# A change to a kernel

A Trainium2 kernel in raw Bass. Each change is traced through the code before it is run; then its result is given, and at the end why.

## The inputs

From the reference program:

~~~python
D_MODEL = 1024
BATCH = 1
SEQ = 256
DEPTH = 2
CHUNK = 64
POOL_WIDTH = D_MODEL // 2
POOL_WINDOWS = (2, 4, 8, 16)
N_POOL_GROUPS = len(POOL_WINDOWS)
POOL_GROUP = POOL_WIDTH // N_POOL_GROUPS
SB_WIDTH = D_MODEL - POOL_WIDTH
SB_HEAD_DIM = 64
SB_HEADS = SB_WIDTH // SB_HEAD_DIM
Q_BLOCK = 128
IN_WIDTH = POOL_WIDTH + 3 * SB_WIDTH
D_FF = 2816
N_EXPERTS = 8
TOP_K = 2
EXPERT_FF = 2816
MOE_BLOCK = 256
N_DENSE = (DEPTH + 1) // 2
N_MOE = DEPTH // 2
DN_ALPHA = (2 * DEPTH) ** 0.25
DN_BETA = (8 * DEPTH) ** -0.25
LN_EPS = 1e-5
HG_HEADS = 4
HG_KDIM = 128
HG_VDIM = 128
HG_CHUNK = 64
ATT_GROUPS = ((128, 1), (512, 4), (2048, 16))
N_GROUPS = 3
ATT_HEADS = 4
ATT_DIM = 128
ROPE_THETA = 500000.0
ROPE_DIM = ATT_DIM // 4
D_FF_2 = 4 * D_MODEL
EPS = 1e-6
HG_QK_W = HG_HEADS * HG_KDIM
HG_V_W = HG_HEADS * HG_VDIM
ATT_W = ATT_HEADS * ATT_DIM
ATT_QKV_W = 3 * N_GROUPS * ATT_W
SPLITS = (HG_QK_W, HG_QK_W, HG_V_W, HG_V_W, ATT_QKV_W, D_MODEL, D_MODEL)
def setup_inputs(seed=0):
    out = dict(first_inputs(seed))
    for name, value in second_inputs(seed + 1).items():
        if name != "x":
            out[name + "_2"] = value
    return out
def setup_inputs(seed=0):
    import zlib
    import numpy as np
    out = dict(_drawn_inputs(seed))
    spreads = {}
    factors = {'norm1_g_2': 5.761, 'hg_lower_bounds_2': 3.783, 'hg_norm_g_2': 7.642}
    for name, (base, spread) in spreads.items():
        noise = np.random.default_rng([zlib.crc32(name.encode()), seed]).standard_normal(out[name].shape)
        drawn = base * np.exp(spread * noise) if base else spread * noise
        out[name] = __import__('jax').numpy.asarray(drawn.astype(out[name].dtype))
    for name, factor in factors.items():
        out[name] = (out[name] * factor).astype(out[name].dtype)
    return out
~~~

## The kernel

This version passes the check below. Parts that the changes do not touch are left out, as marked.

~~~python
from contextlib import ExitStack, contextmanager
import numpy as np
import concourse.bass as bass
from concourse import mybir
F32 = mybir.dt.float32
F32R = mybir.dt.float32r
I8 = mybir.dt.int8
I32 = mybir.dt.int32
ALU = mybir.AluOpType
ACT = mybir.ActivationFunctionType
AX = mybir.AxisListType.X
P = 128
D = 1024
S = 256
TT = S // P
KT = D // P
DEPTH = 2
ALPHA = (2 * DEPTH) ** 0.25
# ... lines 19 to 24 left out
FF = 2816
FT = FF // P
E = 8
# ... lines 28 to 43 left out
PAIRS = 4
# ... lines 45 to 49 left out
N_FFN = 2 * FT + FT
N_EXPERT = 2 * FT + FT
N_LAYER = 2 * len(LAYER_COLS) + 8 + KT + NT2 + NT2
# ... lines 53 to 92 left out
def flat(ap):
    return ap.rearrange("p a s -> p (a s)")
class Own:
    def __init__(self, sem):
        self.sem, self.n = sem, 0
    def up(self):
        self.n += 1
        return self.n
class Sides:
    def __init__(self):
        self.running = []
    def add(self, first, steps):
# ... lines 105 to 127 left out
def expert_loads(wg, wu, wd):
    g, u = (w.rearrange("(k p) n -> p k n", p=P) for w in (wg, wu))
    loads = []
    for j in range(FT // 2):
# ... lines 132 to 134 left out
    return loads + row_loads(wd, FT)
# ... lines 136 to 138 left out
def all_loads(A):
    loads = mixer_loads(A, 0)
    wg, wu = (A[n][0].rearrange("(k p) n -> p k n", p=P) for n in ("ffn_wg", "ffn_wu"))
    for j in range(FT // 2):
        loads += column_loads(wg, [j]) + column_loads(wu, [j])
    loads += row_loads(A["ffn_wd"][0], FT) + mixer_loads(A, 1)
    for e in range(E):
        loads += expert_loads(A["moe_wg"][0, e], A["moe_wu"][0, e], A["moe_wd"][0, e])
    for layer in range(DEPTH):
# ... lines 148 to 155 left out
AT_MOE = 2 * N_MIXER + N_FFN
AT_LAYER = (AT_MOE + E * N_EXPERT, AT_MOE + E * N_EXPERT + N_LAYER)
N_PIECES = AT_LAYER[1] + N_LAYER
# ... lines 159 to 165 left out
        self.cast, self.used = k.sem(name + "cast"), k.sem(name + "used")
# ... lines 167 to 176 left out
class Chip:
    def __init__(self, nc, A, const_at, ctx):
        self.nc, self.A, self.const_at, self.ctx = nc, A, const_at, ctx
        self.sems = {}
# ... lines 181 to 186 stand in the diff
        self.tables = self.sb("tables", 64)
        self.second_const = self.sb("second_const", A["const_second"].shape[1])
        self.hg_levels = self.sb("hg_levels", A["const_levels"].shape[1], I8).rearrange(
            "p (l s) -> p l s", l=len(HG_LEVELS) + 1)
        self.lbs = self.sb("lbs", 48)
        self.banks = [ctx.enter_context(nc.psum_tensor(f"bank{i}", [P, 512], F32))[:, :] for i in range(8)]
        self.own_dve, self.own_act = Own(self.sem("own_dve")), Own(self.sem("own_act"))
        self.own_pool = Own(self.sem("own_pool"))
        self.weights = Stream(self, "", self.sb, all_loads(A), RAW, PAIRS)
        self.used = self.weights.used
# ... lines 197 to 199 left out
    def sb(self, name, n, dt=F32):
        return self.ctx.enter_context(self.nc.sbuf_tensor(name, [P, n], dt))[:, :]
    def sem(self, name):
        if name not in self.sems:
            self.sems[name] = self.ctx.enter_context(self.nc.semaphore(name))
        return self.sems[name]
# ... lines 206 to 218 left out
        self.neg_ge, self.neg_ones, self.before = fc("neg_ge"), fc("neg_ones"), fc("before")
# ... lines 220 to 222 left out
    def area(self, name):
        with ExitStack() as stack:
            def take(what, n, a=None, b=None, dt=F32):
                v = stack.enter_context(self.nc.sbuf_tensor(f"{name}_{what}", [P, n], dt))[:, :]
                if b is not None:
                    return v.rearrange("p (a b c) -> p a b c", a=a, b=b)
                return v if a is None else v.rearrange("p (a b) -> p a b", a=a)
            yield take
def sync_weights(k, st, upto):
    q = k.nc.sync
    while st.next_load <= min(upto, st.pieces - 1) // 2:
        i = st.next_load
        before = i - len(st.raw)
# ... lines 236 to 239 left out
        for rows, cols, src in load.parts:
            q.dma_start(raw[:, rows, cols], src).then_inc(st.landed[i % len(st.raw)], 16)
        st.next_load += 1
def scalar_casts(k, st, upto):
    q = k.nc.scalar
    while st.next_cast <= min(upto, st.pieces - 1):
        n = st.next_cast
        raw, high, _ = st.views(n)
        if n % 2 == 0:
            q.wait_ge(st.landed[n // 2 % len(st.raw)], st.landed_count(n // 2))
        if n >= len(st.high):
            q.wait_ge(st.used, n - len(st.high) + 1)
        q.copy(high, raw).then_inc(st.cast, 1)
        st.next_cast += 1
def vector_lows(k, st, upto):
    q = k.nc.vector
    while st.next_low <= min(upto, st.pieces - 1):
        n = st.next_low
        raw, high, low = st.views(n)
        q.wait_ge(st.cast, n + 1)
        q.tensor_tensor(low, raw, high.bitcast(F32), ALU.subtract).then_inc(st.low_made, 1)
        st.next_low += 1
# ... lines 262 to 296 left out
def tensor_transposes(k, src, ready):
    T = k.nc.tensor
    ident = k.shared_const("ident")
    for t in range(TT):
        T.wait_ge(*ready[t])
        for g in range(2):
            for i in range(4):
                mm = T.transpose(k.banks[2 * t + g][:, i * P:(i + 1) * P],
                                 src[:, t, (4 * g + i) * P:(4 * g + i + 1) * P], ident)
# ... lines 306 to 308 left out
    base = 4 * k.transposed
# ... lines 310 to 316 left out
    base = 4 * k.transposed
# ... lines 318 to 325 left out
def scalar_root(k, src, dst):
# ... lines 327 to 329 left out
    q.activation(dst, src, ACT.Sqrt).then_inc(k.sem("root"), 1)
def scalar_root_ahead(k):
    k.nc.scalar.activation(k.stats[:, 56:57], k.shared_const("ones")[:, 0:1], ACT.Sqrt)
def vector_root(k, v, r):
    V, own = k.nc.vector, k.own_dve
# ... lines 335 to 338 left out
    V.wait_ge(own.sem, own.up())
    V.scalar_tensor_tensor(out=step, in0=r, scalar=v, in1=r, op0=ALU.mult, op1=ALU.mult).then_inc(own.sem, 1)
    V.wait_ge(own.sem, own.up())
    V.tensor_scalar(step, step, -0.5, 1.5, ALU.mult, ALU.add).then_inc(own.sem, 1)
    V.wait_ge(own.sem, own.up())
    V.tensor_tensor(r, r, step, ALU.mult).then_inc(own.sem, 1)
    V.wait_ge(own.sem, own.up())
def norm_columns(k, t):
# ... lines 347 to 364 stand in the diff
    V.scalar_tensor_tensor(out=h[:, t, :], in0=h[:, t, :], scalar=rstd, in1=gains[:, 1, :],
                           op0=ALU.mult, op1=ALU.add).then_inc(k.sem("normed"), 1)
def scalar_layer_norm(k, t):
    _, _, rstd, var = norm_columns(k, t)
    scalar_root(k, var, rstd)
def vector_residual(k, first_bank, t, ready):
    V, own, h = k.nc.vector, k.own_dve, k.h
    V.wait_ge(*ready)
    for half in range(2):
        cols = h[:, t, half * 512:(half + 1) * 512]
        V.scalar_tensor_tensor(out=cols, in0=cols, scalar=ALPHA, in1=k.banks[first_bank + 2 * t + half],
                               op0=ALU.mult, op1=ALU.add).then_inc(own.sem, 1)
        n = own.up()
    V.wait_ge(own.sem, n)
def vector_residual_norm(k, first_bank, end, gains_ready):
    k.halves += 1
    vector_residual(k, first_bank, 0, (k.sem("half_done"), k.halves))
    vector_layer_norm(k, 0, gains_ready)
    vector_residual(k, first_bank, 1, (k.used, end))
    vector_layer_norm(k, 1, gains_ready)
def scalar_residual_norm(k, end):
    scalar_root_ahead(k)
    scalar_layer_norm(k, 0)
    scalar_casts(k, k.weights, end + PAIRS - 1)
# ... lines 389 to 394 stand in the diff
    k.nc.scalar.dma_start(k.gains[:, 1, :], b.partition_broadcast(P)).then_inc(k.sem("loaded_gains"), 16)
class MixerArea:
    def __init__(self, take):
        self.uT, self.qT, self.kT = (take(n, 4 * S, 4) for n in ("u", "q", "k"))
# ... lines 399 to 450 left out
def scalar_stick(k, m, layer, w):
    A_, own = k.nc.scalar, k.own_act
    zb = (4, 5) if w == 0 else (6, 7)
    ex, mg = m.expo[w], m.mag[w]
    for pair in (w, w + 2):
# ... lines 456 to 458 left out
        for e in range(2):
            A_.activation(mg[:, e, :], k.banks[zb[e]][:, 0:384], ACT.Abs).then_inc(own.sem, 1)
            got = own.up()
        A_.wait_ge(own.sem, got)
        A_.activation(ex, mg, ACT.Exp, scale=-1.0).then_inc(own.sem, 1)
        A_.wait_ge(own.sem, own.up())
        A_.activation(mg, ex, ACT.Ln, bias=1.0).then_inc(k.sem(f"stick_soft{w}"), 1)
# ... lines 466 to 476 left out
def vector_stick(k, m, layer, w):
    V, own = k.nc.vector, k.own_dve
# ... lines 479 to 481 left out
    for pair in (w, w + 2):
# ... lines 483 to 486 left out
        for e in range(2):
            V.scalar_tensor_tensor(out=sp[:, e, :], in0=k.banks[zb[e]][:, 0:384], scalar=0.0, in1=mg[:, e, :],
                                   op0=ALU.max, op1=ALU.add).then_inc(own.sem, 1)
            got = own.up()
# ... lines 491 to 496 left out
        for e in range(2):
            z = k.banks[zb[e]]
            V.scalar_tensor_tensor(out=ex[:, e, 0:P], in0=z[:, 0:P], scalar=0.0, in1=k.before_bias,
                                   op0=ALU.min, op1=ALU.add)
            V.scalar_tensor_tensor(out=ex[:, e, 256:384], in0=z[:, 256:384], scalar=0.0, in1=k.before_bias,
                                   op0=ALU.min, op1=ALU.add)
# ... lines 503 to 511 left out
def gpsimd_pool(k, m, layer):
    G, own = k.nc.gpsimd, k.own_pool
    G.wait_ge(k.sem("projected"), 8 * layer + 2)
    src = m.uT
    for g, w_ in enumerate(POOL_WINDOWS):
        lag = w_ // 2
        dst = m.sums if g % 2 == 0 else m.lagged
        G.tensor_copy(dst[:, g:4, 0:lag], src[:, g:4, 0:lag]).then_inc(own.sem, 1)
        own.up()
        G.tensor_tensor(dst[:, g:4, lag:S], src[:, g:4, lag:S], src[:, g:4, 0:S - lag], ALU.add).then_inc(own.sem, 1)
        G.wait_ge(own.sem, own.up())
        src = dst
    for g in range(4):
        s_ = m.pooled(g)
        G.tensor_tensor(s_, s_, k.inv_count[:, g, :], ALU.mult).then_inc(own.sem, 1)
        G.wait_ge(own.sem, own.up())
# ... lines 528 to 541 left out
def scalar_pool(k, m, layer):
    A_ = k.nc.scalar
    for _ in range(3):
        yield
    for g in range(4):
        yield
        A_.wait_ge(k.sem("pool_mapped"), 4 * layer + g + 1)
        A_.activation(m.pooled(g), k.banks[3][:, 0:256], ACT.Copy,
                      scale=k.vec("pool_scale", layer, 4)[:, g:g + 1]).then_inc(k.sem("pool_scaled"), 1)
# ... lines 551 to 554 left out
    V = k.nc.vector
# ... lines 556 to 568 left out
def mixer_sides(pool, sticks):
    sides = Sides()
    sides.add(4, pool)
    for stick in sticks:
        sides.add(8, stick)
    return sides
def tensor_mixer(k, m, layer):
# ... lines 576 to 579 left out
    tensor_transposes(k, k.h, [norm_ready(k, t) for t in range(TT)])
    for c, (name, j, _) in enumerate(MIXER_COLS):
# ... lines 582 to 601 left out
def scalar_mixer(k, m, layer):
    A_, base = k.nc.scalar, AT_MIXER[layer]
# ... lines 604 to 610 left out
    for c, (name, j, _) in enumerate(MIXER_COLS):
        for half in range(2):
            i = 2 * c + half
            scalar_casts(k, k.weights, base + i + PAIRS - 1)
            sides.at(i)
        A_.wait_ge(k.used, base + 2 * c + 2)
        src = tile2(k.banks[c % 3])
        if name == "v":
            A_.copy(m.v[:, :, j * 256:(j + 1) * 256], src).then_inc(k.sem("projected"), 1)
        else:
            dst = {"u": m.uT, "q": m.qT, "k": m.kT}[name][:, 2 * j:2 * j + 2, :]
            A_.activation(dst, src, ACT.Copy, scale=0.125 if name == "q" else 1.0).then_inc(k.sem("projected"), 1)
        if layer == 1 and c == 1:
            scalar_lower_bounds(k)
    for i in range(16, 16 + KT - TAIL):
        scalar_casts(k, k.weights, base + i + PAIRS - 1)
# ... lines 627 to 630 left out
def vector_mixer(k, m, layer):
    base = AT_MIXER[layer]
    sides = mixer_sides(vector_pool(k, m, layer), [vector_stick(k, m, layer, w) for w in range(2)])
    vector_transposes(k)
    for i in range(16 + KT - TAIL):
        vector_lows(k, k.weights, base + i + PAIRS - 1)
# ... lines 637 to 639 left out
    vector_lows(k, k.weights, base + N_MIXER)
    sides.finish()
    vector_residual_norm(k, 0, base + N_MIXER, (k.sem("loaded_gains"), 32 * (2 * layer + 1)))
# ... lines 643 to 647 left out
def vector_lower_bounds(k):
    V, own = k.nc.vector, k.own_dve
# ... lines 650 to 655 left out
    V.scalar_tensor_tensor(out=k.lbs[:, 4:8], in0=x_, scalar=0.0, in1=l_, op0=ALU.min, op1=ALU.subtract).then_inc(
        own.sem, 1)
    V.wait_ge(own.sem, own.up())
    V.tensor_tensor(k.lbs[:, 12:16], k.lbs[:, 4:8], x_, ALU.subtract).then_inc(own.sem, 1)
    V.wait_ge(own.sem, own.up())
def scalar_lower_bounds(k):
    A_, own = k.nc.scalar, k.own_act
# ... lines 663 to 665 left out
    A_.wait_ge(own.sem, own.up())
    A_.activation(l_, n_, ACT.Exp, scale=-1.0).then_inc(own.sem, 1)
    A_.wait_ge(own.sem, own.up())
    A_.activation(l_, l_, ACT.Ln, bias=1.0).then_inc(k.sem("bounds_soft"), 1)
class FfnArea:
    def __init__(self, take):
        self.levels_in = take("levels_in", (len(HG_LEVELS) + 1) * P)
        self.hid = [take(n, FT * S, FT, dt=F32R) for n in ("hid_high", "hid_low")]
        self.gate = [take(f"gate{i}", 512, 2) for i in range(2)]
def tensor_ffn(k, m):
    T = k.nc.tensor
    tensor_transposes(k, k.h, [norm_ready(k, t) for t in range(TT)])
    for j in range(FT // 2):
        for which in range(2):
# ... lines 680 to 686 left out
    for i in range(FT - TAIL):
        piece = tensor_piece(k, k.weights)
        T.wait_ge(k.sem("hid_low"), i // 2 + 1)
        for t in range(TT):
            mm = row_product(k, piece, m.hid, i, t, FT, 4)
        mm.then_inc(k.used, 1)
    tensor_tail(k, m.hid, FT, 4, lambda i: (k.sem("hid_low"), i // 2 + 1))
def scalar_ffn(k, m):
    A_, base = k.nc.scalar, AT_FFN
    A_.wait_ge(*norm_ready(k, 1))
# ... lines 697 to 700 left out
    for j in range(FT // 2):
        at = base + 4 * j
        scalar_casts(k, k.weights, at + PAIRS - 1)
        scalar_casts(k, k.weights, at + PAIRS)
# ... lines 705 to 707 left out
        A_.activation(m.gate[j % 2], tile2(k.banks[2 * (j % 2)]), ACT.Silu).then_inc(k.sem("gate_out"), 1)
        scalar_casts(k, k.weights, at + PAIRS + 1)
        scalar_casts(k, k.weights, at + PAIRS + 2)
        A_.wait_ge(k.sem("gated"), j + 1)
        A_.copy(m.hid[0][:, 2 * j:2 * j + 2, :], m.gate[j % 2]).then_inc(k.sem("hid_high"), 1)
    for i in range(FT - TAIL):
        scalar_casts(k, k.weights, base + 2 * FT + i + PAIRS - 1)
    scalar_casts(k, k.weights, base + N_FFN)
    scalar_residual_norm(k, base + N_FFN)
def vector_ffn(k, m):
    V, base = k.nc.vector, AT_FFN
    vector_transposes(k)
    for j in range(FT // 2):
        at = base + 4 * j
        vector_lows(k, k.weights, at + PAIRS + 2)
        V.wait_ge(k.used, at + 4)
        V.wait_ge(k.sem("gate_out"), j + 1)
        V.tensor_tensor(m.gate[j % 2], tile2(k.banks[2 * (j % 2) + 1]), m.gate[j % 2], ALU.mult).then_inc(
            k.sem("gated"), 1)
        V.wait_ge(k.sem("hid_high"), j + 1)
        V.tensor_tensor(m.hid[1][:, 2 * j:2 * j + 2, :], m.gate[j % 2], m.hid[0][:, 2 * j:2 * j + 2, :].bitcast(F32),
                        ALU.subtract).then_inc(k.sem("hid_low"), 1)
    for i in range(FT - TAIL):
        vector_lows(k, k.weights, base + 2 * FT + i + PAIRS - 1)
    vector_lows(k, k.weights, base + N_FFN)
    vector_residual_norm(k, 4, base + N_FFN, (k.sem("loaded_gains"), 32 * 2))
# ... lines 734 to 737 left out
class MoeArea:
    def __init__(self, take):
# ... lines 740 to 743 left out
        self.r.update({n: take(n, TT * (E + 1), TT) for n in ("sel", "gate")})
        self.mx = take("mx", 8)
        self.base = take("base", 2 * TT * (E + 1), 2, TT)
# ... lines 747 to 749 left out
        self.y = [take(f"y{i}", D) for i in range(2)]
        self.hidT = [take(n, FT * SLOTS, FT, dt=F32R) for n in ("hidT_high", "hidT_low")]
        self.gate_s, self.hid_s = [take(f"gate_s{i}", 256) for i in range(2)], [take(f"hid_s{i}", 256) for i in range(2)]
        self.total = take("total", TT * D, TT)
def tensor_route(k, m):
    T = k.nc.tensor
    ident, ones = k.shared_const("ident"), k.shared_const("ones")
    tensor_transposes(k, k.h, [norm_ready(k, t) for t in range(TT)])
    T.wait_ge(*x_ready(k, 1))
    T.wait_ge(k.sem("router_low"), 1)
    for i in range(KT):
        for v in k.x:
            mm = T.matmul(k.banks[4][0:2 * E, 0:S], m.router_split[:, i, :], v[:, i, :],
                          start=(i == 0 and v is k.x[0]), stop=(i == KT - 1 and v is k.x[1]))
# ... lines 764 to 770 left out
    bank, sel = k.banks[5], m.r["sel"]
    T.matmul(bank[:, 0:E], k.upto, sel[:, 0, 0:E], start=True, stop=True)
    T.matmul(bank[:, E:2 * E], k.upto, sel[:, 1, 0:E], start=True, stop=False)
    T.matmul(bank[:, E:2 * E], ones, sel[:, 0, 0:E], start=False, stop=True)
    T.matmul(bank[:, 2 * E:3 * E], ones, sel[:, 0, 0:E], start=True, stop=False)
    T.matmul(bank[:, 2 * E:3 * E], ones, sel[:, 1, 0:E], start=False, stop=True).then_inc(k.sem("ranked"), 1)
def scalar_route(k, m):
    A_ = k.nc.scalar
# ... lines 779 to 789 stand in the diff
    V, own, r, mx = k.nc.vector, k.own_dve, m.r, m.mx
    ones = k.shared_const("ones")
    def in_turn(inst):
        inst.then_inc(own.sem, 1)
        V.wait_ge(own.sem, own.up())
    def bc(col):
        return col.unsqueeze(2).to_broadcast((P, TT, E))
    def choose(source, sel, col):
        in_turn(V.tensor_reduce(mx[:, col:col + 2], source, AX, ALU.max))
        in_turn(V.tensor_tensor(r["t0"], source, bc(mx[:, col:col + 2]), ALU.is_equal))
        for t in range(TT):
            in_turn(V.tensor_tensor_scan(r["t1"][:, t, :], ones[:, 0:E], r["t0"][:, t, :], 0.0, ALU.mult, ALU.add))
        in_turn(V.tensor_scalar(r["t1"], r["t1"], 1.0, None, ALU.is_equal))
        in_turn(V.tensor_tensor(sel, r["t0"], r["t1"], ALU.mult))
# ... lines 804 to 807 left out
    vector_lows(k, k.weights, AT_MOE + 1)
# ... lines 809 to 811 left out
    in_turn(V.tensor_tensor(r["logits"], r["logits"], parts[:, :, 1, :], ALU.add))
    choose(r["logits"], r["first"], 0)
    in_turn(V.scalar_tensor_tensor(out=r["rest"], in0=r["first"], scalar=-3.0e38, in1=r["logits"],
                                   op0=ALU.mult, op1=ALU.add))
    choose(r["rest"], r["second"], 2)
    V.tensor_tensor(mx[:, 4:6], mx[:, 2:4], mx[:, 0:2], ALU.subtract).then_inc(k.sem("second_apart"), 1)
    V.wait_ge(k.sem("second_share"), 1)
    in_turn(V.tensor_scalar(mx[:, 6:8], mx[:, 4:6], 1.0, None, ALU.add))
    in_turn(V.reciprocal(mx[:, 6:8], mx[:, 6:8]))
# ... lines 821 to 827 stand in the diff
    vector_lows(k, k.weights, AT_MOE + 2)
    V.wait_ge(k.sem("ranked"), 1)
    ranks = k.banks[5][:, 0:2 * E].rearrange("p (t e) -> p t e", t=TT)
    in_turn(V.tensor_scalar(m.base[:, 0, :, 0:E], ranks, -1.0, None, ALU.add))
# ... lines 832 to 838 stand in the diff
    ones = k.shared_const("ones")
    table, table_i = k.tables[:, 0:32], k.tables[:, 32:64].bitcast(I32)
    over, order, hit = table[:, 0:8], table[:, 8:16], table[:, 24:32]
    def in_turn(inst):
        inst.then_inc(own.sem, 1)
        V.wait_ge(own.sem, own.up())
    in_turn(V.tensor_scalar(over, k.banks[5][:, 2 * E:3 * E], float(SLOTS), None, ALU.is_gt))
    in_turn(V.tensor_tensor_scan(order, ones[:, 0:E], over, 0.0, ALU.mult, ALU.add))
    for j in range(OVER):
# ... lines 848 to 851 left out
        in_turn(V.tensor_reduce(table[:, 16 + j:17 + j], hit, AX, ALU.add))
    in_turn(V.tensor_copy(table[:, 19:20], table[:, 20:21]))
    in_turn(V.tensor_scalar(table[:, 20:23], table[:, 20:23], -float(E), float(E), ALU.mult, ALU.add))
    in_turn(V.tensor_tensor(table[:, 20:23], table[:, 20:23], table[:, 16:19], ALU.add))
# ... lines 856 to 858 left out
        self.st, self.n, self.column, self.block, self.over = st, n, column, block, over
        self.xs, self.y, self.pickT = m.xs[n % 2], m.y[n % 2], m.pickT[n % 2]
        self.base = N_EXPERT * (n - E) if over else AT_MOE + N_EXPERT * n
def vector_gather(k, m, u):
    V, n = k.nc.vector, u.n
    if n:
        V.wait_ge(k.sem("pickT_turned"), n)
    for t in range(TT):
        V.tensor_scalar(m.pick[:, t, :], k.iota, m.base[:, u.block, t, u.column], m.r["sel"][:, t, u.column],
                        ALU.is_equal, ALU.mult).then_inc(k.sem("picked"), 1)
    V.wait_ge(k.sem("picked"), 2 * n + 2)
    for t in range(TT):
        V.tensor_scalar(m.pickg[:, t, :], m.pick[:, t, :], m.r["gate"][:, t, u.column], None, ALU.mult).then_inc(
# ... lines 872 to 911 left out
    A_, n = k.nc.scalar, u.n
# ... lines 913 to 923 left out
def tensor_scatter(k, m, u):
# ... lines 925 to 927 left out
    for i in range(4):
        t, half = divmod(i, 2)
        if i == 0:
            ahead = n + 1 < E
            T.wait_ge(k.sem("pickT_made"), n + 2 if ahead else n + 1)
        elif i == 1:
            T.wait_ge(k.sem("xs_low"), 2 * (n + 2 if ahead else n + 1))
# ... lines 935 to 939 left out
    yield
def vector_scatter(k, m, u):
    V, n = k.nc.vector, u.n
    for i in range(4):
# ... lines 944 to 949 stand in the diff
def no_scatter():
    for _ in range(5):
        yield
# ... lines 953 to 958 stand in the diff
    def turn(j):
        bank = k.banks[2 + j % 2]
        T.wait_ge(k.sem("expert_gated"), 11 * n + j + 1)
        if j >= 2:
            T.wait_ge(k.sem("hidT_low"), 11 * n + j - 1)
        for i in range(2):
            mm = T.transpose(bank[:, i * P:(i + 1) * P], m.hid_s[j % 2][:, i * P:(i + 1) * P], ident)
        mm.then_inc(k.sem("hid_turned"), 1)
    for j in range(FT // 2):
        for part in range(4):
# ... lines 969 to 975 left out
                mm = three(T, k.banks[j % 2], [v[:, i, :] for v in u.xs], [v[:, kk, :] for v in piece],
                           start=(i == 0), stop=(i == KT - 1))
            mm.then_inc(st.used, 1)
            if part % 2:
# ... lines 980 to 987 stand in the diff
        if i == 0 and n:
            T.wait_ge(k.sem("y_made_act"), n)
            T.wait_ge(k.sem("y_made_dve"), n)
        for half in range(2):
            mm = three(T, k.banks[4 + half], [v[:, i, :] for v in m.hidT],
                       [v[:, 0, half * 512:(half + 1) * 512] for v in piece], start=(i == 0), stop=(i == FT - 1))
        mm.then_inc(st.used, 1)
def scalar_expert(k, m, u, sides):
    A_, n, st = k.nc.scalar, u.n, u.st
    base = u.base
    ahead = len(st.high) - 1
    def turn(j):
        A_.wait_ge(k.sem("hid_turned"), 11 * n + j + 1)
        A_.copy(m.hidT[0][:, 2 * j:2 * j + 2, :], tile2(k.banks[2 + j % 2][:, 0:2 * P])).then_inc(
            k.sem("hidT_high"), 1)
    for j in range(FT // 2):
        for part in range(4):
            scalar_casts(k, st, base + 4 * j + part + ahead)
            if part % 2:
                sides.at(4 * j + part)
        if j:
            turn(j - 1)
        A_.wait_ge(st.used, base + 4 * j + 4)
# ... lines 1011 to 1019 stand in the diff
def vector_expert(k, m, u, sides):
    V, n, st = k.nc.vector, u.n, u.st
    base = u.base
    ahead = len(st.high) - 1
    def turn(j):
        at = (slice(None), slice(2 * j, 2 * j + 2))
        V.wait_ge(k.sem("hidT_high"), 11 * n + j + 1)
        V.tensor_tensor(m.hidT[1][at], tile2(k.banks[2 + j % 2][:, 0:2 * P]), m.hidT[0][at].bitcast(F32),
                        ALU.subtract).then_inc(k.sem("hidT_low"), 1)
    for j in range(FT // 2):
        for part in range(4):
            vector_lows(k, st, base + 4 * j + part + ahead)
            if part % 2:
                sides.at(4 * j + part)
        if j:
            turn(j - 1)
# ... lines 1036 to 1044 stand in the diff
def expert_turn(k, m, e):
    return Turn(m, k.weights, e, slice(e, e + 1), 0, False)
def expert_sides(e, scatter, gather):
    sides = Sides()
    steps = [scatter(e - 1) if e else no_scatter()]
    if e + 1 < E:
        steps.append(gather(e + 1))
    sides.add(0, in_order(*steps))
# ... lines 1053 to 1090 left out
def overflow(k, m, take):
# ... lines 1092 to 1096 left out
    with nc.If(any_over):
# ... lines 1098 to 1106 left out
        st = Stream(k, "over_", take, loads, 1, 1)
        sync_weights(k, st, st.pieces)
        for j in range(OVER):
# ... lines 1110 to 1113 left out
            tensor_expert(k, m, u, Sides())
            scalar_expert(k, m, u, Sides())
            vector_expert(k, m, u, Sides())
            for q in (tensor_scatter, vector_scatter):
                for _ in q(k, m, u):
# ... lines 1119 to 1135 stand in the diff
        self.v_att = take("v_att", TT * 1536, TT)
        with k.area(f"hg{layer}") as take:
            self.q, self.z_f, v = (take(n, W4, 4) for n in ("q", "z_f", "v"))
            self.k, self.v = self.z_f, flat(v).rearrange("p (t n) -> p t n", t=TT)
# ... lines 1140 to 1144 left out
            self.xn = work[:, 0:TT * D].rearrange("p (t d) -> p t d", t=TT)
# ... lines 1146 to 1154 left out
class MlpArea:
    def __init__(self, take):
        self.hid = [take(n, NT2 * S, NT2, dt=F32R) for n in ("hid_high", "hid_low")]
        self.xn = take("xn", TT * D, TT)
# ... lines 1159 to 1161 left out
def scalar_rms(k, t, scratch, ready):
    A_ = k.nc.scalar
    ss, rstd = rms_columns(k, t)
    A_.wait_ge(*ready)
    A_.activation(scratch, k.h[:, t, :], ACT.Square, accum_out=ss).then_inc(k.sem("squares"), 1)
    scalar_root(k, ss, rstd)
def vector_rms(k, t, dst, gain, gains_ready):
    V = k.nc.vector
    ss, rstd = rms_columns(k, t)
    k.squared += 1
    V.wait_ge(k.sem("squares"), k.squared)
    V.tensor_scalar(ss, ss, 1.0 / D, RMS_EPS, ALU.mult, ALU.add).then_inc(k.sem("variance"), 1)
    V.wait_ge(k.sem("variance"), k.inverted + 1)
    vector_root(k, ss, rstd)
    V.wait_ge(*gains_ready)
    V.scalar_tensor_tensor(out=dst, in0=k.h[:, t, :], scalar=rstd, in1=gain, op0=ALU.mult,
                           op1=ALU.mult).then_inc(k.sem("normed"), 1)
def vector_add(k, first_bank, t, ready):
    V = k.nc.vector
    V.wait_ge(*ready)
    for half in range(2):
        cols = k.h[:, t, half * 512:(half + 1) * 512]
        V.tensor_tensor(cols, cols, k.banks[first_bank + 2 * t + half], ALU.add).then_inc(k.sem("residual"), 1)
def norm_source(k, t):
    if k.residuals == 0:
        return k.sem("normed"), 2 * k.normed - 3 + t
    return k.sem("residual"), 4 * k.residuals - 2 + 2 * t
# ... lines 1189 to 1203 left out
def tensor_recurrence(k, a, layer, p):
# ... lines 1205 to 1212 left out
    elif li is not None:
# ... lines 1214 to 1244 left out
def scalar_soft(k, a, src):
    A_, own = k.nc.scalar, k.own_act
    A_.activation(a.w0, src, ACT.Abs).then_inc(own.sem, 1)
    A_.wait_ge(own.sem, own.up())
    A_.activation(a.w0, a.w0, ACT.Exp, scale=-1.0).then_inc(own.sem, 1)
    A_.wait_ge(own.sem, own.up())
    A_.activation(a.w0, a.w0, ACT.Ln, bias=1.0).then_inc(k.sem("hg_soft"), 1)
def scalar_recurrence(k, a, layer, p):
    A_, own, n = k.nc.scalar, k.own_act, layer
    li = level_at(p, AT_LEVELS)
    if p == 4:
        A_.wait_ge(*evicted(k, layer, ZF + 1))
        scalar_soft(k, a, flat(a.z_f))
    elif p == 8:
        A_.wait_ge(k.sem("hg_one_less"), n + 1)
        A_.activation(flat(a.k), a.w2, ACT.Exp).then_inc(k.sem("hg_k"), 1)
# ... lines 1261 to 1267 left out
    elif li is not None:
# ... lines 1269 to 1275 left out
    elif p == AT_HG_OUT + 4:
        A_.wait_ge(k.sem("hg_mean"), 2 * n + 2)
        A_.activation(a.w1, a.w1, ACT.Ln).then_inc(own.sem, 1)
        A_.wait_ge(own.sem, own.up())
        A_.activation(a.w1, a.w1, ACT.Exp, scale=-0.5).then_inc(k.sem("hg_root"), 1)
# ... lines 1281 to 1284 left out
def vector_recurrence(k, a, layer, p):
    V, own, n, levels = k.nc.vector, k.own_dve, layer, len(HG_LEVELS) + 1
    zf, dec4 = flat(a.z_f), as4(a.decay)
# ... lines 1288 to 1296 left out
    if p == 5:
        V.wait_ge(k.sem("hg_soft"), 2 * n + 1)
        V.scalar_tensor_tensor(out=a.w1, in0=zf, scalar=0.0, in1=a.w0, op0=ALU.min, op1=ALU.subtract).then_inc(
            own.sem, 1)
        own.up()
    elif p == 6:
        V.wait_ge(own.sem, own.n)
        V.tensor_tensor(as4(a.w1), as4(a.w1), log_rest, ALU.add).then_inc(own.sem, 1)
        own.up()
# ... lines 1306 to 1310 left out
    elif p == 9:
        V.tensor_tensor(as4(a.w1), as4(a.w1), log_lb, ALU.max).then_inc(own.sem, 1)
        own.up()
    elif p == 11:
        V.wait_ge(own.sem, own.n)
        V.wait_ge(k.sem("hg_soft"), 2 * n + 2)
        V.tensor_tensor(a.w1, a.w1, a.w0, ALU.add).then_inc(own.sem, 1)
        own.up()
    elif p in (12, 13):
        V.wait_ge(own.sem, own.n)
        for c in range(4 * (p - 12), 4 * (p - 11)):
            cols = slice(c * P, (c + 1) * P)
            V.tensor_tensor_scan(a.decay[:, cols], k.shared_const("ones"), a.w1[:, cols], 0.0, ALU.mult,
                                 ALU.add).then_inc(own.sem, 1)
            own.up()
# ... lines 1326 to 1329 left out
    elif p == 15:
# ... lines 1331 to 1334 left out
        own.up()
        V.tensor_tensor(as4(a.w1)[:, :, P:S], as4(a.w0)[:, :, P:S], a.q[:, :, P:S], ALU.mult).then_inc(
            k.sem("hg_across"), 1)
    elif relative is not None:
# ... lines 1339 to 1349 left out
    elif scaled is not None:
# ... lines 1351 to 1356 left out
        w0, w1, w2, q, kk = (v.rearrange("p (n s) -> p n s", s=2 * lv) for v in (a.w0, a.w1, a.w2, flat(a.q), flat(a.k)))
        V.tensor_tensor(w2[:, :, 0:lv], w0[:, :, 0:lv], kk[:, :, 0:lv], ALU.mult).then_inc(own.sem, 1)
        own.up()
# ... lines 1360 to 1364 left out
    elif kept is not None:
# ... lines 1366 to 1375 left out
    elif p == AT_HG_OUT + 3:
        for half in range(2):
            V.wait_ge(k.sem("hg_summed"), 2 * n + half + 1)
            V.tensor_scalar(a.w1[:, half * 512:(half + 1) * 512], k.banks[6 + half], 1.0 / P, RMS_EPS, ALU.mult,
                            ALU.add).then_inc(k.sem("hg_mean"), 1)
    elif p == AT_HG_OUT + 5:
        V.wait_ge(k.sem("hg_root"), n + 1)
        for half in range(2):
            cols = a.w1[:, half * 512:(half + 1) * 512]
            V.tensor_tensor(cols, cols, k.banks[4 + half], ALU.mult).then_inc(own.sem, 1)
            own.up()
    elif p == AT_HG_OUT + 6:
        V.wait_ge(own.sem, own.n)
        V.tensor_tensor(as4(a.w1), as4(a.w1), norm_g, ALU.mult).then_inc(own.sem, 1)
        own.up()
# ... lines 1391 to 1402 left out
    own, swapped = a.rope[which]
# ... lines 1404 to 1414 left out
def vector_rope(k, a, layer, which, step):
    V, n = k.nc.vector, 2 * layer + which
    own, swapped = (v.rearrange("p (a s) -> p a s", a=3) for v in a.rope[which])
# ... lines 1418 to 1424 left out
    else:
        V.wait_ge(k.sem("rope_scaled"), 2 * n + 2)
        V.tensor_tensor(own, own, swapped, ALU.add).then_inc(k.sem("rotated"), 1)
ROPE_STEPS = ((AT_HG_OUT, AT_HG_OUT + 1, AT_HG_OUT + 2), (AT_HG_OUT + 4, AT_HG_OUT + 4, AT_HG_OUT + 8))
def sync_layer(k, a, layer):
    base = AT_LAYER[layer]
    for which in range(2):
        sync_weights(k, k.weights, base + 2 * (QK + 6 * which + 6) + 11)
        sync_rope_in(k, a, layer, which)
    for which in range(2):
# ... lines 1435 to 1483 left out
    A_, b0 = k.nc.scalar, 2 + 3 * w
    masked, probs_T = a.masked[w], a.probs_T[w]
    first, second = masked[:, 0:384], masked[:, 384:1152]
    st = k.stats[:, 48 + 8 * w:56 + 8 * w]
# ... lines 1488 to 1492 left out
        A_.activation(first, first, ACT.Exp, bias=st[:, 2:3], accum_out=st[:, 4:5]).then_inc(k.sem(f"att_exp{w}"), 1)
        A_.activation(second, second, ACT.Exp, bias=st[:, 3:4], accum_out=st[:, 5:6]).then_inc(
            k.sem(f"att_exp{w}"), 1)
# ... lines 1496 to 1507 left out
def vector_attention(k, a, layer, w):
    V, own, b0 = k.nc.vector, k.own_dve, 2 + 3 * w
    scale = float(P) ** -0.5
# ... lines 1511 to 1514 left out
    st = k.stats[:, 48 + 8 * w:56 + 8 * w]
    for hd in range(w, ATT_HEADS, 2):
# ... lines 1517 to 1521 left out
        V.scalar_tensor_tensor(out=first.rearrange("p (g s) -> p g s", g=3),
                               in0=k.banks[b0][:, 0:384].rearrange("p (g s) -> p g s", g=3), scalar=scale,
                               in1=own_mask, op0=ALU.mult, op1=ALU.add).then_inc(own.sem, 1)
        got = own.up()
        for b, g0, ng in ((b0 + 1, 0, 2), (b0 + 2, 2, 1)):
            src = k.banks[b][:, 0:ng * S].rearrange("p (g n s) -> p g n s", g=ng, n=2)
            for half, mask in ((0, prev_mask), (1, own_mask)):
                V.scalar_tensor_tensor(out=sec4[:, g0:g0 + ng, half, :], in0=src[:, :, half, :], scalar=scale,
                                       in1=mask[:, g0:g0 + ng, :], op0=ALU.mult, op1=ALU.add).then_inc(own.sem, 1)
                got = own.up()
        V.wait_ge(own.sem, got)
        V.tensor_reduce(st[:, 0:1], first, AX, ALU.max).then_inc(own.sem, 1)
        own.up()
        V.tensor_reduce(st[:, 1:2], second, AX, ALU.max).then_inc(own.sem, 1)
        V.wait_ge(own.sem, own.up())
# ... lines 1537 to 1541 left out
        V.wait_ge(own.sem, own.up())
        V.tensor_scalar(first, first, st[:, 6:7], None, ALU.mult).then_inc(own.sem, 1)
        own.up()
# ... lines 1545 to 1556 left out
def attention_sides(attention):
    sides = Sides()
    for w in range(2):
        sides.add(AT_ATT + 2 * w, attention(w))
# ... lines 1561 to 1566 left out
    before = n - 4 if n < AB else AB - 2 + n - AB if n < AB + 2 else n - 2
# ... lines 1568 to 1571 left out
def tensor_branch(k, src, layer, u, ready):
# ... lines 1573 to 1581 left out
    for j in range(2):
        for kk in range(4):
            mm = three(T, out[:, j, :], [v[:, kk, j * P:(j + 1) * P] for v in piece], [v[:, kk, :] for v in src],
                       start=(kk == 0 and j == 0), stop=(kk == 3))
    mm.then_inc(k.used, 1)
def tensor_layer(k, a, layer):
    T = k.nc.tensor
    sides = attention_sides(lambda w: tensor_attention(k, a, layer, w))
    tensor_transposes(k, a.xn, [norm_ready(k, t) for t in range(TT)])
# ... lines 1591 to 1614 left out
def scalar_evict(k, a, layer, n):
    q = k.nc.scalar
    if n < Q:
        dst, fn = a.z_f[:, 2 * n:2 * n + 2, :], ACT.Copy
    elif n < VH:
        dst, fn = a.q[:, 2 * (n - Q):2 * (n - Q) + 2, :], ACT.Silu
    elif n < QK:
        dst, fn = a.v[:, :, (n - VH) * 256:(n - VH + 1) * 256], ACT.Copy
    elif n < GH:
        dst, fn = a.qkT[:, 2 * (n - QK):2 * (n - QK) + 2, :], ACT.Copy
    elif n < VA:
        dst, fn = a.g[:, 2 * (n - GH):2 * (n - GH) + 2, :], ACT.Sigmoid
    elif n < AB:
        dst, fn = a.v_att[:, :, (n - VA) * 256:(n - VA + 1) * 256], ACT.Copy
    else:
        dst, fn = a.gate_ab[:, 2 * (n - AB):2 * (n - AB) + 2, :], ACT.Sigmoid
    q.wait_ge(k.used, AT_LAYER[layer] + 2 * n + 2)
    if n == AB:
        q.wait_ge(k.sem("hg_out"), layer + 1)
    q.activation(dst, tile2(k.banks[bank_of(n)]), fn).then_inc(k.sem("evicted"), 1)
# ... lines 1635 to 1646 stand in the diff
        if p == AT_BRANCH + 4:
            sides.finish()
        if AT_BRANCH + 5 <= p < AT_OUT + 1:
            scalar_y(k, a, layer, p - AT_BRANCH - 5)
# ... lines 1651 to 1656 left out
    A_ = k.nc.scalar
    A_.wait_ge(k.sem("y_summed"), 4 * layer + c + 1)
    A_.copy(k.x[0][:, 2 * c:2 * c + 2, :], a.gate_ab[:, 8 + 2 * c:10 + 2 * c, :]).then_inc(k.sem("y_high"), 1)
def vector_branch(k, a, layer, u):
    V = k.nc.vector
    gates = a.gate_ab[:, 2 * u:2 * u + 2, :]
    V.wait_ge(k.used, AT_LAYER[layer] + AT_BRANCH + u + 1)
    V.wait_ge(*evicted(k, layer, N_COLS - 1))
    V.tensor_tensor(gates, tile2(k.banks[u % 2]), gates, ALU.mult).then_inc(k.sem("branch_read"), 1)
    if u >= 4:
        V.wait_ge(k.sem("branch_read"), 8 * layer + u + 1)
        V.tensor_tensor(gates, gates, a.gate_ab[:, 2 * u - 8:2 * u - 6, :], ALU.add).then_inc(k.sem("y_summed"), 1)
def vector_y(k, a, layer, c):
    V, tiles = k.nc.vector, slice(2 * c, 2 * c + 2)
    V.wait_ge(k.sem("y_high"), 4 * layer + c + 1)
    V.tensor_tensor(k.x[1][:, tiles, :], a.gate_ab[:, 8 + 2 * c:10 + 2 * c, :], k.x[0][:, tiles, :].bitcast(F32),
                    ALU.subtract).then_inc(k.sem("y_low"), 1)
def vector_layer(k, a, layer):
# ... lines 1675 to 1681 stand in the diff
            sides.finish()
        vector_recurrence(k, a, layer, p)
        for which in range(2):
            for step in range(3):
# ... lines 1686 to 1692 left out
        vector_lows(k, k.weights, base + p + PAIRS - 1)
    vector_lows(k, k.weights, base + AT_UP)
# ... lines 1695 to 1697 left out
def gpsimd_layer(k, a, layer):
    G = k.nc.gpsimd
    G.wait_ge(*norm_ready(k, 1))
    G.memset(a.att[:, :, 0:2, :], 0.0).then_inc(k.sem("hg_cleared"), 1)
def tensor_mlp(k, m, layer):
    T = k.nc.tensor
    tensor_transposes(k, m.xn, [norm_ready(k, t) for t in range(TT)])
# ... lines 1705 to 1717 left out
        mm.then_inc(k.used, 1)
    tensor_tail(k, m.hid, NT2, 4, lambda i: (k.sem("up_low"), 16 * layer + i // 2 + 1))
def scalar_mlp(k, m, layer):
    A_, base = k.nc.scalar, AT_LAYER[layer] + AT_UP
# ... lines 1722 to 1727 stand in the diff
        n = 16 * layer + j
        scalar_casts(k, k.weights, base + 2 * j + PAIRS)
        A_.wait_ge(k.used, base + 2 * j + 2)
        if j >= 2:
# ... lines 1732 to 1735 left out
    for i in range(NT2 - TAIL):
        scalar_casts(k, k.weights, base + NT2 + i + PAIRS - 1)
    scalar_casts(k, k.weights, base + 2 * NT2)
    scalar_root_ahead(k)
# ... lines 1740 to 1746 stand in the diff
        n = 16 * layer + j
        vector_lows(k, k.weights, base + 2 * j + PAIRS)
        V.wait_ge(k.sem("up_high"), n + 1)
        V.tensor_tensor(m.hid[1][:, 2 * j:2 * j + 2, :], m.relu[j % 2], m.hid[0][:, 2 * j:2 * j + 2, :].bitcast(F32),
                        ALU.subtract).then_inc(k.sem("up_low"), 1)
    for i in range(NT2 - TAIL):
        vector_lows(k, k.weights, base + NT2 + i + PAIRS - 1)
    vector_lows(k, k.weights, base + 2 * NT2)
# ... lines 1755 to 1767 left out
def scalar_first(k, const):
    q = k.nc.scalar
    for i, name in enumerate(("ln_in_g", "ln_in_b")):
        q.dma_start(k.gains[:, i, :], k.A[name].partition_broadcast(P)).then_inc(k.sem("loaded_start"), 16)
# ... lines 1772 to 1776 left out
    scalar_casts(k, k.weights, PAIRS - 1)
    q.wait_ge(k.sem("loaded_consts"), 32)
def vector_first(k):
    for t in range(TT):
        k.nc.vector.wait_ge(k.sem(f"loaded_x{t}"), 16)
        vector_layer_norm(k, t, (k.sem("loaded_start"), 32))
    vector_lows(k, k.weights, PAIRS - 1)
    k.nc.vector.wait_ge(k.sem("loaded_shared"), 16)
    k.nc.vector.wait_ge(k.sem("loaded_consts"), 32)
# ... lines 1786 to 1792 stand in the diff
    for t in range(TT):
        vector_rms(k, t, k.h[:, t, :], k.gains[:, 0, :], (k.sem("loaded_final"), 16))
        s.wait_ge(*norm_ready(k, t))
        s.dma_start(k.A["out"][0, t * P:(t + 1) * P, :], k.h[:, t, :]).then_inc(k.sem("stored"), 16)
    s.wait_ge(k.sem("stored"), 16 * TT)
def write_program(nc, A, const_at):
    with ExitStack() as ctx:
# ... lines 1800 to 1802 left out
        sync_weights(k, k.weights, AT_LAYER[0] + 2 * RAW)
        with k.area("first") as take:
# ... lines 1805 to 1808 left out
            for layer in range(DEPTH):
# ... lines 1810 to 1837 left out
        for layer in range(DEPTH):
# ... lines 1839 to 1856 left out
INPUTS = ("x", "ln_in_g", "ln_in_b", "w_in", "pool_w", "w_out", "ln1_g", "ln1_b", "ffn_wg", "ffn_wu", "ffn_wd",
          "moe_router", "moe_wg", "moe_wu", "moe_wd", "ln2_g", "ln2_b", "w_in_2", "w_branch_a_2", "w_branch_b_2",
          "w_out_2", "w_up_2", "w_down_2", "final_norm_g_2", "norm1_g_2", "norm2_g_2")
def lay_out(inputs):
# ... lines 1861 to 1869 left out
    for layer in range(DEPTH):
# ... lines 1871 to 1877 left out
def declare(nc, arrays):
    A = {}
    for n, a in arrays.items():
        A[n] = nc.dram_tensor("in_" + n, a.shape, mybir.dt.from_np(a.dtype), kind="ExternalInput").ap()
    A["out"] = nc.dram_tensor("out_0", (1, S, D), F32, kind="ExternalOutput").ap()
# ... lines 1883 to 1891 left out
~~~

## The check

Each version is built for the chip and then run in the instruction-level simulator with its race detector on. The run must end, and the outputs must be finite and agree with the reference within bounds. A version can fail by a data race, a semaphore race, a deadlock, NaN or inf, wrong values, a read of memory that it has not written, or a refusal by the build. The simulator fills memory that was never written with NaN and refuses most reads of bytes that still belong to an earlier tile.

## Change 1, to the kernel above

~~~diff
--- before.py
+++ after.py
@@ -181,6 +181,7 @@
         self.h = self.sb("h", TT * D).rearrange("p (t d) -> p t d", t=TT)
         self.x = [self.sb(n, KT * S, F32R).rearrange("p (k s) -> p k s", k=KT) for n in ("x_high", "x_low")]
         self.gains = self.sb("gains", 2 * D).rearrange("p (i d) -> p i d", i=2)
+        self.norm1 = self.sb("norm1", D)
         self.shared = self.sb("shared", A["const_shared"].shape[1])
         self.vecs = self.sb("vecs", A["vecs"].shape[1])
         self.stats = self.sb("stats", 64)
@@ -347,18 +348,19 @@
     st = k.stats[:, 16 * t:16 * t + 12].rearrange("p (a b) -> p a b", a=2)
     mv = k.stats[:, 16 * t + 12:16 * t + 14]
     return st, mv, k.stats[:, 16 * t + 14:16 * t + 15], k.stats[:, 16 * t + 15:16 * t + 16]
-def vector_layer_norm(k, t, gains_ready):
+def vector_layer_norm(k, t, gains_ready, src=None):
     V, own, h, gains = k.nc.vector, k.own_dve, k.h, k.gains
     st, mv, rstd, var = norm_columns(k, t)
+    src = h[:, t, :] if src is None else src
     for i in range(2):
-        V.bn_stats(st[:, i, :], h[:, t, i * 512:(i + 1) * 512]).then_inc(own.sem, 1)
+        V.bn_stats(st[:, i, :], src[:, i * 512:(i + 1) * 512]).then_inc(own.sem, 1)
         n = own.up()
     V.wait_ge(own.sem, n)
     V.bn_aggr(mv, st).then_inc(own.sem, 1)
     V.wait_ge(own.sem, own.up())
     V.tensor_scalar(var, mv[:, 1:2], LN_EPS, None, ALU.add).then_inc(k.sem("variance"), 1)
     V.wait_ge(*gains_ready)
-    V.scalar_tensor_tensor(out=h[:, t, :], in0=h[:, t, :], scalar=mv[:, 0:1], in1=gains[:, 0, :],
+    V.scalar_tensor_tensor(out=h[:, t, :], in0=src, scalar=mv[:, 0:1], in1=gains[:, 0, :],
                            op0=ALU.subtract, op1=ALU.mult).then_inc(own.sem, 1)
     own.up()
     vector_root(k, var, rstd)
@@ -389,6 +391,9 @@
     scalar_layer_norm(k, 1)
 def norm_ready(k, t):
     return k.sem("normed"), 2 * k.normed - 1 + t
+def scalar_norm1(k, layer):
+    k.nc.scalar.dma_start(k.norm1, k.A["norm1_g_2"][layer:layer + 1, :].partition_broadcast(P)).then_inc(
+        k.sem("loaded_norm1"), 16)
 def scalar_gains(k, g, b):
     k.nc.scalar.wait_ge(*norm_ready(k, 1))
     k.nc.scalar.dma_start(k.gains[:, 0, :], g.partition_broadcast(P)).then_inc(k.sem("loaded_gains"), 16)
@@ -779,11 +784,14 @@
     A_.dma_start(m.router, k.A["moe_router"][0].rearrange("(k p) e -> p k e", p=P)).then_inc(
         k.sem("loaded_router"), 16)
     scalar_gains(k, k.A["ln2_g"][1:2, :], k.A["ln2_b"][1:2, :])
+    scalar_norm1(k, 0)
     scalar_transposes(k)
     A_.wait_ge(k.sem("loaded_router"), 16)
     A_.copy(m.router_split[:, :, 0:E], m.router).then_inc(k.sem("router_high"), 1)
     A_.wait_ge(k.sem("logits"), 1)
     A_.copy(m.logits_T[0:2 * E, :], k.banks[4][0:2 * E, 0:S]).then_inc(k.sem("logits_copied"), 1)
+    for t in range(TT):
+        A_.activation(m.total[:, t, :], k.h[:, t, :], ACT.Copy, scale=ALPHA).then_inc(k.sem("total_made"), 1)
     A_.wait_ge(k.sem("second_apart"), 1)
     A_.activation(m.mx[:, 4:6], m.mx[:, 4:6], ACT.Exp).then_inc(k.sem("second_share"), 1)
 def vector_route(k, m):
@@ -821,7 +829,7 @@
     in_turn(V.tensor_tensor(mx[:, 4:6], mx[:, 4:6], mx[:, 6:8], ALU.mult))
     in_turn(V.tensor_tensor(r["t0"], r["first"], bc(mx[:, 6:8]), ALU.mult))
     in_turn(V.tensor_tensor(r["t1"], r["second"], bc(mx[:, 4:6]), ALU.mult))
-    V.wait_ge(k.sem("zeroed"), 4)
+    V.wait_ge(k.sem("zeroed"), 3)
     in_turn(V.tensor_tensor(r["gate"][:, :, 0:E], r["t0"], r["t1"], ALU.add))
     V.tensor_tensor(r["sel"][:, :, 0:E], r["first"], r["second"], ALU.add).then_inc(k.sem("routed"), 1)
     V.wait_ge(k.sem("routed"), 1)
@@ -832,7 +840,7 @@
     in_turn(V.tensor_scalar(m.base[:, 1, :, 0:E], ranks, -1.0 - SLOTS, None, ALU.add))
 def gpsimd_route(k, m):
     k.nc.gpsimd.wait_ge(*norm_ready(k, 1))
-    for v in (m.total, m.r["sel"], m.r["gate"], m.base):
+    for v in (m.r["sel"], m.r["gate"], m.base):
         k.nc.gpsimd.memset(v, 0.0).then_inc(k.sem("zeroed"), 1)
 def vector_over(k):
     V, own = k.nc.vector, k.own_dve
@@ -944,6 +952,8 @@
         t, half = divmod(i, 2)
         yield
         V.wait_ge(k.sem("scattered"), 4 * n + i + 1)
+        if n == 0:
+            V.wait_ge(k.sem("total_made"), t + 1)
         cols = m.total[:, t, half * 512:(half + 1) * 512]
         V.tensor_tensor(cols, cols, k.banks[6 + half], ALU.add).then_inc(k.sem("added"), 1)
     yield
@@ -953,6 +963,7 @@
 def in_order(*work):
     for g in work:
         yield from g
+LAST_TURN = 2
 def tensor_expert(k, m, u, sides):
     T, n, st = k.nc.tensor, u.n, u.st
     ident = k.shared_const("ident")
@@ -980,8 +991,9 @@
                 sides.at(4 * j + part)
         if j:
             turn(j - 1)
-    turn(FT // 2 - 1)
     for i in range(FT):
+        if i == LAST_TURN:
+            turn(FT // 2 - 1)
         piece = tensor_piece(k, st)
         if i % 2 == 0:
             T.wait_ge(k.sem("hidT_low"), 11 * n + i // 2 + 1)
@@ -1011,9 +1023,9 @@
         if j >= 2:
             A_.wait_ge(k.sem("hid_turned"), 11 * n + j - 1)
         A_.activation(m.gate_s[j % 2], k.banks[j % 2][:, 0:256], ACT.Silu).then_inc(k.sem("expert_gate"), 1)
-    scalar_casts(k, st, base + 2 * FT + ahead)
-    turn(FT // 2 - 1)
-    for i in range(1, FT):
+    for i in range(FT):
+        if i == LAST_TURN:
+            turn(FT // 2 - 1)
         scalar_casts(k, st, base + 2 * FT + i + ahead)
     A_.wait_ge(st.used, base + N_EXPERT)
     A_.copy(u.y[:, 0:512], k.banks[4]).then_inc(k.sem("y_made_act"), 1)
@@ -1036,9 +1048,9 @@
         V.wait_ge(k.sem("expert_gate"), 11 * n + j + 1)
         V.tensor_tensor(m.hid_s[j % 2], k.banks[j % 2][:, 256:512], m.gate_s[j % 2], ALU.mult).then_inc(
             k.sem("expert_gated"), 1)
-    vector_lows(k, st, base + 2 * FT + ahead)
-    turn(FT // 2 - 1)
-    for i in range(1, FT):
+    for i in range(FT):
+        if i == LAST_TURN:
+            turn(FT // 2 - 1)
         vector_lows(k, st, base + 2 * FT + i + ahead)
     V.wait_ge(st.used, base + N_EXPERT)
     V.tensor_copy(u.y[:, 512:D], k.banks[5]).then_inc(k.sem("y_made_dve"), 1)
@@ -1119,17 +1131,14 @@
                     pass
         nc.vector.wait_ge(k.sem("added"), 4 * (E + OVER))
 def vector_moe_norm(k, m):
-    V, own = k.nc.vector, k.own_dve
+    for t in range(TT):
+        vector_layer_norm(k, t, (k.sem("loaded_gains"), 32 * 4), m.total[:, t, :])
     vector_lows(k, k.weights, AT_LAYER[0] + PAIRS - 1)
-    for t in range(TT):
-        V.scalar_tensor_tensor(out=k.h[:, t, :], in0=k.h[:, t, :], scalar=ALPHA, in1=m.total[:, t, :],
-                               op0=ALU.mult, op1=ALU.add).then_inc(own.sem, 1)
-        V.wait_ge(own.sem, own.up())
-        vector_layer_norm(k, t, (k.sem("loaded_gains"), 32 * 4))
 def scalar_moe_norm(k):
-    scalar_casts(k, k.weights, AT_LAYER[0] + PAIRS - 1)
+    scalar_root_ahead(k)
     for t in range(TT):
         scalar_layer_norm(k, t)
+    scalar_casts(k, k.weights, AT_LAYER[0] + PAIRS - 1)
 class LayerArea:
     def __init__(self, k, layer, take):
         self.qkT = take("qkT", 24 * S, 24)
@@ -1635,12 +1644,12 @@
 def scalar_layer(k, a, layer):
     A_, base = k.nc.scalar, AT_LAYER[layer]
     sides = attention_sides(lambda w: scalar_attention(k, a, layer, w))
-    for i, name in enumerate(("norm1_g_2", "norm2_g_2")):
-        A_.wait_ge(*norm_source(k, 1))
-        A_.dma_start(k.gains[:, i, :], k.A[name][layer:layer + 1, :].partition_broadcast(P)).then_inc(
-            k.sem("loaded_norms"), 16)
     for t in range(TT):
         scalar_rms(k, t, a.xn[:, t, :], norm_source(k, t))
+    A_.dma_start(k.gains[:, 1, :], k.A["norm2_g_2"][layer:layer + 1, :].partition_broadcast(P)).then_inc(
+        k.sem("loaded_norm2"), 16)
+    if layer == DEPTH - 1:
+        A_.dma_start(k.gains[:, 0, :], k.A["final_norm_g_2"].partition_broadcast(P)).then_inc(k.sem("loaded_final"), 16)
     scalar_transposes(k)
     for p in range(AT_OUT + KT - TAIL):
         scalar_casts(k, k.weights, base + p + PAIRS - 1)
@@ -1675,7 +1684,7 @@
     V, base = k.nc.vector, AT_LAYER[layer]
     sides = attention_sides(lambda w: vector_attention(k, a, layer, w))
     for t in range(TT):
-        vector_rms(k, t, a.xn[:, t, :], k.gains[:, 0, :], (k.sem("loaded_norms"), 32 * (layer + 1)))
+        vector_rms(k, t, a.xn[:, t, :], k.norm1, (k.sem("loaded_norm1"), 16 * (layer + 1)))
     vector_transposes(k)
     for p in range(AT_OUT + KT - TAIL):
         if p == AT_BRANCH + 4:
@@ -1722,6 +1731,9 @@
     scalar_root_ahead(k)
     for t in range(TT):
         scalar_rms(k, t, m.xn[:, t, :], norm_source(k, t))
+    if layer + 1 < DEPTH:
+        A_.wait_ge(*norm_ready(k, 1))
+        scalar_norm1(k, layer + 1)
     scalar_casts(k, k.weights, base + PAIRS - 1)
     scalar_transposes(k)
     for j in range(NT2 // 2):
@@ -1740,7 +1752,7 @@
 def vector_mlp(k, m, layer):
     V, base = k.nc.vector, AT_LAYER[layer] + AT_UP
     for t in range(TT):
-        vector_rms(k, t, m.xn[:, t, :], k.gains[:, 1, :], (k.sem("loaded_norms"), 32 * (layer + 1)))
+        vector_rms(k, t, m.xn[:, t, :], k.gains[:, 1, :], (k.sem("loaded_norm2"), 16 * (layer + 1)))
     vector_lows(k, k.weights, base + PAIRS - 1)
     vector_transposes(k)
     for j in range(NT2 // 2):
@@ -1786,7 +1798,6 @@
 def final_norm(k):
     q, V, s = k.nc.scalar, k.nc.vector, k.nc.sync
     q.wait_ge(*norm_ready(k, 1))
-    q.dma_start(k.gains[:, 0, :], k.A["final_norm_g_2"].partition_broadcast(P)).then_inc(k.sem("loaded_final"), 16)
     for t in range(TT):
         scalar_rms(k, t, k.gains[:, 1, :], norm_source(k, t))
     k.normed += 1
~~~

### Trace

1. Hunks in the diff's order.
   - `Chip`: new SBUF buffer `norm1`, [128, 1024] fp32, 4096 bytes per partition.
   - `vector_layer_norm`: optional `src` in place of `h[:, t, :]` for `bn_stats` and the first `scalar_tensor_tensor`.
   - `scalar_norm1`: DMA from the ACT queue into `norm1`, semaphore `loaded_norm1` +16.
   - `scalar_route`: `scalar_norm1(k, 0)`; two ACT copies write `m.total` = ALPHA·h, `total_made` +1 each.
   - `vector_route`, `gpsimd_route`: `zeroed` 4 becomes 3; the memset of `total` goes.
   - `vector_scatter`: a wait on `total_made` when n == 0.
   - `tensor_expert`, `scalar_expert`, `vector_expert`: `turn(10)` moves to i == 2 of the down loop.
   - MoE norm: reads `total` directly; casts and lows come after the norms; `scalar_root_ahead` added (`stats[:, 56:57]`).
   - `scalar_layer`, `vector_layer`, `scalar_mlp`, `vector_mlp`, `final_norm`: `loaded_norms` splits into `loaded_norm1` and `loaded_norm2`; the final gain load moves to layer 1.

2. Space for `norm1`. The growth is 4 KiB per partition of 208 KiB usable. The areas' peak depends on omitted lines (`RAW`, `LayerArea`), so no total can be formed. This stays a residual risk.

3. `total` before its first read. The two ACT writes follow `scalar_gains`, which does `wait_ge(*norm_ready(k, 1))`, so both tiles of `h` are final. The first read is the add in `vector_scatter` at n = 0: i = 0, 1 have t = 0 and wait for 1; i = 2, 3 wait for 2. Each wait covers exactly its tile. Overflow turns have n ≥ 8 and need no wait, since DVE has already met 2. Older contents of the bytes: earlier DVE, PE and ACT users precede the norm whose `normed` ACT waited on; that leaves Pool work. The printed Pool work, `gpsimd_pool`, is consumed through `pool_mapped` and `pool_scaled` before that norm. An omitted Pool reader cannot be excluded by line, but none is shown.

4. `zeroed`. The list is now `sel`, `gate`, `base`: three increments, and the wait is 3. The count agrees. The old wait also covered `total`, whose writer now has its own semaphore.

5. Does the ACT copy of `h` collide with the later DVE write of `h`? DVE met `total_made` ≥ 2 in the first scatter, long before the norm writes `h[:, t, :]`. Closed by `V.wait_ge(k.sem("total_made"), t + 1)`. Do the copies delay ACT into a cycle? They wait on nothing new, and `second_apart` is set by DVE without needing `total`. No cycle.

6. Arithmetic of the norm. Formerly ALPHA·h + Σ; now `total` starts as ALPHA·h and the sums are added. The value is the same up to rounding. `ACT.Copy` with a float `scale` is an activation affine, legal from SBUF to SBUF. The first `scalar_tensor_tensor` takes `in0=src` and writes `h`, and the second reads `h` after `vector_root`, whose own-semaphore waits stand between.

7. The adds on `total` and `bn_stats` are both DVE, and the Trainium skill's VectorE page says its drain does not make a same-engine read-after-write safe. Which wait covers the last adds? Printed is `wait_ge(k.sem("added"), 4 * (E + OVER))`, inside `nc.If`. For the branch not taken, the covering wait would be in omitted lines. The old `scalar_tensor_tensor` read the same `total` on the same engine; only `vector_lows` stood between, and its `cast` wait for piece `AT_LAYER[0]+3` reaches PE's `used`, not the last `added`. So the removed lows carried no ordering for these adds. The move itself removes no needed wait.

8. MoE norm order across engines. ACT: root ahead, then `scalar_root` for t = 0, 1 against `variance`, then casts. DVE: norm t = 0, 1, then lows. The norms need no casts; gains need `loaded_gains` 128, issued in `scalar_route`. No cycle. `stats[:, 56:57]` is also column 0 of attention's w = 1 statistics. The attention write comes on DVE after `normed` of this norm, which follows `root`, signalled by a later ACT instruction. The skill gives ACT a strict FIFO queue, though FIFO alone is not a claim on completion; the chain root, normed, squares lies between, and no other reader of that column is printed in between. The suspicion ends there.

9. Lifetime of `total` after the norm. Printed writers of the next area wait on the norm: `scalar_rms` on `norm_source` (normed 2·normed−3+t), `gpsimd_layer` on `norm_ready`. `sync_layer` first calls `sync_weights` up to `base + 2*(QK+6)+11`, whose slots free only as the stream advances far into the layer. Ordered.

10. The moved turn, n = 0, with four slots (`ahead` = 3). At j = 10, part 3, casts reach piece 46. PE after `turn(9)`: i = 0 waits `hidT_low` 1 and uses piece 44; i = 1 uses 45; then `turn(10)` waits `expert_gated` 11 and `hidT_low` 9, writes bank 2, `hid_turned` 11. ACT: i = 0 casts 47, needing `used` 44; i = 1 casts 48, needing `used` 45, which PE reaches at i = 0; then waits `hid_turned` 11 and sets `hidT_high` 11. DVE: lows 47, 48, then `hidT_low` 11. PE needs `hidT_low` 2 at i = 2, 6 at i = 10, 11 at i = 20. All satisfiable.

11. The overflow stream, `Stream(..., 1, 1)`, if one slot: `ahead` = 0. ACT casts 44 (needs `used` 44), 45 (needs 45, from PE i = 0), then the turn; PE turns after piece 45. Cast 46 follows, needing `used` 46, already given. DVE lows 44 and 45 precede its turn, so PE i = 1 is fed. No deadlock.

12. Banks and buffers of the move. Bank 2 was last read by turn 8, covered by `hidT_low` 9. The next expert's `turn(0)` writes bank 2 with no `hidT_low` wait for j < 2, but PE met 11n+11 at i = 20. The down groups are in banks 4 and 5, so their zero regions are untouched by transposes in bank 2. `hid_s[0]` is rewritten by DVE only after `st.used, base + N_EXPERT`.

13. `norm1`. Layer 0: written once, read after `loaded_norm1` 16. Layer 1: `scalar_mlp` at layer 0 waits `norm_ready(k, 1)`, the MLP norm, after DVE's layer norm reads; then the DMA brings the count to 32, which layer 1 waits for. The first load was met before the second is issued, so no increments mix. That ACT wait cannot block: both `squares` and roots were already issued and DVE's gain depends on `loaded_norm2` issued earlier.

14. `gains[:, 1, :]`. Layer 0: the load follows `scalar_rms` waits on both tiles of the MoE norm. Layer 1: follows `residual` of both tiles, which come after the MLP read. Counts 16, 32 match. `gains[:, 0, :]` takes the final gain at layer 1; its last reader was the MoE norm, and `norm1` has replaced it since. `loaded_final` reaches 16. `final_norm` uses only `gains[:, 1, :]` as scratch, after `norm_ready(k, 1)`.

15. No printed line yields a fault. The riskiest new access is the ACT write of `total`, closed by `total_made` before the first add. What remains unseen is SBUF room for 4 KiB and omitted neighbours. The forecast is a pass.

Verdict before the run: it passes the check (chance of passing: 83 in 100).

### Result

The version failed with a data race.

~~~text
RaceCondition: Single-core race (core 0)
WRITE(hg1_work) without proper synchronization with prior op READ(mlp0_hid_low) which is PE instruction #9283, but this WRITE is only synchronized with PE instructions through #9271.
Prior Instruction I-21186 :  PE Matmult out=[dt.float32@bank7_set:[[512, 128], [1, 512]]] in=[dt.float32r@w_high0_set+512:[[1024, 128], [1, 512]], dt.float32r@mlp0_hid_low_set+7808:[[8192, 128], [1, 128]]] start_tensor_calc=False stop_tensor_calc=False tile_size=(128, 128) tile_position=(0, 0)  update:S[used]++1
Current Instruction I-24166 : ACT Activation wait:S[residual]>=6 out=[dt.float32@hg1_work_set:[[3072, 128], [1, 1024]], dt.float32@stats_set+40:[[64, 128], [1, 1]]] in=[dt.float32@h_set:[[2048, 128], [1, 1024]], 0, 1, 0] func=ActivationFunctionType.Square  update:S[squares]++1
~~~

## Trying a fix

The current instruction is layer 1's `Square` for tile 0 in `scalar_rms`: it writes `hg1_work` under `residual` >= 6. The prior one, PE #9283, reads `mlp0_hid_low` into bank 7, tile 1's second half (4 + 2 + 1). PE is covered only through #9271. `norm_source` gives 4 * 2 - 2 = 6 for tile 0 and 8 for tile 1. Six counts the adds of tile 0, so tile 1's matmuls may still run on bytes that the new area reuses. The change removed the loop whose `A_.wait_ge(*norm_source(k, 1))` came before both squares. A repair must restore that wait ahead of the first square. One line in `scalar_layer` also covers layer 0; `scalar_mlp` was not altered there, and `final_norm` keeps its leading wait.

~~~diff
--- before.py
+++ after.py
@@ -1645,4 +1645,5 @@
     A_, base = k.nc.scalar, AT_LAYER[layer]
     sides = attention_sides(lambda w: scalar_attention(k, a, layer, w))
+    A_.wait_ge(*norm_source(k, 1))
     for t in range(TT):
         scalar_rms(k, t, a.xn[:, t, :], norm_source(k, t))
~~~

With `residual` >= 8 first, both tiles' adds are done, and they follow the last PE reads of the hidden buffers. The same wait stood at this place before the change, and DVE issues all these adds before it waits for `squares`, so no cycle arises. No count or space changes. The remaining risk is a second fault hidden behind this one in layer 1 or the final norm, where the gain loads moved; their printed readers are ordered. Chance of passing: 90 in 100.

The patched version passed the check.

The run confirms that the restored wait closes the reported race, with both tiles' adds done before the first square; the patched version was not run on a chip. It cures the fault, not merely the report. It gives up tile 0's square running beside tile 1's last matmuls or, at layer 0, beside tile 1's MoE norm. The run does not show that layer 0 needed the wait. Nor must a repair use this very wait, as the try says: any wait ahead of the first square that covers the last uses of the reused bytes would close the race. The moved gain loads stay.

## Why change 1 failed

A first write into bytes reused from a closed area must wait for the last use of those bytes, not only for its own input. `norm_source(k, 0)` gives the second alone. Before the change, the gain loads' `A_.wait_ge(*norm_source(k, 1))` gave the first too.

On a chip the square could overwrite hidden values that PE still has to read: the Trainium skill's architecture page calls unsynced concurrent access to the same memory a real hazard.

The trace in hindsight. Step 9 went wrong. It listed `scalar_rms` "on `norm_source` (normed 2·normed−3+t)" and ended "Ordered", taking a wait on one tile as a wait on the whole previous area. It never asked what ACT overwrites at layer 1, where the MLP area precedes. Step 15's "No printed line yields a fault" falls with it: the removed wait and the two values of `norm_source` are printed, and the riskiest access was ACT's first square, not its write of `total`.

Step 14 handled the removed gain loop by its DMA counts and never listed the wait that went with it. The half-by-half tail is visible in `vector_residual_norm`, which takes tile 0 at `half_done` and tile 1 at `k.used, end`; `vector_add` has the same per-tile `ready`.

Step 9's layer 0 claim is likewise unproved for the failing version: ACT's first square does not wait for DVE's last read of tile 1 of `m.total`, the `scalar_tensor_tensor` that follows `variance`. Whether those bytes overlap is not reported. In the patched version the wait on `normed` for tile 1 orders that read before the square in any case.

To carry over. When a change removes or moves a wait, alone or with the DMA or other work that it stood before, check what later work on the same queue relied on it, writes into bytes reused from a closed area included. Where the waits that remain are per tile, compute the value of each.
